# A change to a kernel

A Trainium2 kernel in Tile. Each change is traced through the code before it is run; then its result is given, and at the end why.

## The inputs

From the reference program:

~~~python
D_MODEL = 1024
BATCH = 1
SEQ = 256
DEPTH = 2
CTX_LEN = 256
GRID_W = 64
N_MIXERS = 2
N_HEADS = 8
HEAD_DIM = 64
V_DIM = 2 * HEAD_DIM
QK_WIDTH = N_HEADS * 2 * HEAD_DIM
V_WIDTH = N_HEADS * V_DIM
ROPE_THETA = 10000.0
ROPE_PAIRS = HEAD_DIM // 4
N_FOURIER_GROUPS = 4
FOURIER_GROUP = D_MODEL // N_FOURIER_GROUPS
D_FF = 2816
N_MOD = 9
Q_BLOCK = 128
EPS = 1e-6
N_ATTN_LAYERS = (DEPTH + N_MIXERS - 1) // N_MIXERS
N_FOURIER_LAYERS = DEPTH // N_MIXERS
kernel_name = "hybrid_diffattn_fnet_macaron_dit_block"
_drawn_inputs = setup_inputs
def setup_inputs(seed: int = 0) -> dict:
    key = jax.random.key(seed)
    ks = jax.random.split(key, 24)
    nrm = jax.random.normal
    f32 = jnp.float32
    NA, NF = N_ATTN_LAYERS, N_FOURIER_LAYERS
    return {
        "x": nrm(ks[0], (BATCH, SEQ, D_MODEL), f32),
        "c": nrm(ks[1], (BATCH, D_MODEL), f32),
        "ctx": nrm(ks[2], (BATCH, CTX_LEN, D_MODEL), f32),
        "c_ctx": nrm(ks[3], (D_MODEL,), f32),
        "norm_g": 1.0 + 0.05 * nrm(ks[4], (DEPTH, 3, D_MODEL), f32),
        "w_mod": 0.5 * nrm(ks[5], (DEPTH, D_MODEL, N_MOD * D_MODEL), f32) * D_MODEL ** -0.5,
        "b_mod": 0.01 * nrm(ks[6], (DEPTH, N_MOD * D_MODEL), f32),
        "ffn1_w_gu": nrm(ks[7], (DEPTH, D_MODEL, 2 * D_FF), f32) * D_MODEL ** -0.5,
        "ffn1_w_d": nrm(ks[8], (DEPTH, D_FF, D_MODEL), f32) * D_FF ** -0.5,
        "ffn2_w_gu": nrm(ks[9], (DEPTH, D_MODEL, 2 * D_FF), f32) * D_MODEL ** -0.5,
        "ffn2_w_d": nrm(ks[10], (DEPTH, D_FF, D_MODEL), f32) * D_FF ** -0.5,
        "attn_w_qkv": nrm(ks[11], (NA, D_MODEL, 2 * QK_WIDTH + V_WIDTH), f32) * D_MODEL ** -0.5,
        "attn_w_o": nrm(ks[12], (NA, V_WIDTH, D_MODEL), f32) * V_WIDTH ** -0.5,
        "attn_q_g": 1.0 + 0.05 * nrm(ks[13], (NA, HEAD_DIM), f32),
        "attn_k_g": 1.0 + 0.05 * nrm(ks[14], (NA, HEAD_DIM), f32),
        "attn_lam_q1": 0.1 * nrm(ks[15], (NA, HEAD_DIM), f32),
        "attn_lam_k1": 0.1 * nrm(ks[16], (NA, HEAD_DIM), f32),
        "attn_lam_q2": 0.1 * nrm(ks[17], (NA, HEAD_DIM), f32),
        "attn_lam_k2": 0.1 * nrm(ks[18], (NA, HEAD_DIM), f32),
        "attn_sub_g": 1.0 + 0.05 * nrm(ks[19], (NA, V_DIM), f32),
        "fourier_w": nrm(ks[20], (NF, D_MODEL, D_MODEL), f32) * D_MODEL ** -0.5,
    }
def setup_inputs(seed=0):
    import zlib
    import numpy as np
    out = dict(_drawn_inputs(seed))
    spreads = {}
    factors = {'norm_g': 2.694,
     'b_mod': 3.318,
     'attn_q_g': 8.0,
     'attn_k_g': 8.0,
     'attn_lam_q1': 6.559,
     'attn_lam_k1': 8.0,
     'attn_lam_q2': 6.974,
     'attn_lam_k2': 8.0,
     'attn_sub_g': 4.837}
    for name, (base, spread) in spreads.items():
        noise = np.random.default_rng([zlib.crc32(name.encode()), seed]).standard_normal(out[name].shape)
        drawn = base * np.exp(spread * noise) if base else spread * noise
        out[name] = __import__('jax').numpy.asarray(drawn.astype(out[name].dtype))
    for name, factor in factors.items():
        out[name] = (out[name] * factor).astype(out[name].dtype)
    return out
~~~

## The kernel

This version passes the check below.

~~~python
from contextlib import ExitStack, contextmanager, nullcontext
import concourse.bass as bass
import concourse.tile as tile
from concourse import mybir
from concourse.masks import make_identity
from concourse._compat import with_exitstack
F32 = mybir.dt.float32
F32R = mybir.dt.float32r
I32 = mybir.dt.int32
AF = mybir.ActivationFunctionType
ALU = mybir.AluOpType
AX = mybir.AxisListType
P = 128
D = 1024
KT = D // P
NT = 256
DFF = 2816
JT = DFF // P
JH = JT // 2
NH = 8
HD = 64
EPS = 1e-6
LAMBDA_INIT = 0.8 - 0.6 * 1.0
SLICES = ((0, 6), (6, 12), (12, 17), (17, 22))
ADA_SPLIT = 4
ROOM_GU0 = 5.6
ROOM_D0 = 2.2
ROOM1 = 0.75
AHEAD = 60
NFIRST = 3
ABUFS = 2
URGENT = 200
PE_ORDER = False
QPIECES = 2
MORE1 = dict(raw=1, whi=1, wlo=1)
MORE2 = dict(raw=1, whi=1, wlo=1)
TSIM = True
C_COND = 0
C_NG = C_COND + 2 * KT
C_BM = C_NG + 6 * KT
C_SG = C_BM + 2 * 72
C_END = C_SG + 1
R_QG, R_KG, R_LQ1, R_LK1, R_LQ2, R_LK2 = range(0, 6 * HD, HD)
T_COS = 0
T_SIN = T_COS + 2 * HD
T_FD = T_SIN + 2 * HD
NFD = 258
T_TD = T_FD + 2 * NFD
T_END = T_TD + 2 * 3 * NT
@with_exitstack
def tile_kernel(ctx: ExitStack, tc, xyT, small, rows, tables, w_mod0, w_mod, w_gu, w_d0, w_d, w_qkv, w_o, w_f, out):
    nc = tc.nc
    V, S, G, PE = nc.vector, nc.scalar, nc.gpsimd, nc.tensor
    const = ctx.enter_context(tc.tile_pool(name="const", bufs=1))
    raws = ctx.enter_context(tc.tile_pool(name="raws", bufs=3))
    whi = ctx.enter_context(tc.tile_pool(name="whi", bufs=2))
    wlo = ctx.enter_context(tc.tile_pool(name="wlo", bufs=2))
    work = ctx.enter_context(tc.tile_pool(name="work", bufs=2))
    tiny = ctx.enter_context(tc.tile_pool(name="tiny", bufs=4))
    psA = ctx.enter_context(tc.tile_pool(name="psA", bufs=2, space=bass.MemoryType.PSUM))
    psB = ctx.enter_context(tc.tile_pool(name="psB", bufs=2, space=bass.MemoryType.PSUM))
    psC = ctx.enter_context(tc.tile_pool(name="psC", bufs=2, space=bass.MemoryType.PSUM))
    def pB(name):
        return psB.tile([P, 512], F32, tag="psB", name=name)
    def pC(name):
        return psC.tile([P, 512], F32, tag="psC", name=name)
    def pA(name):
        return psA.tile([P, 2, 512], F32, tag="psA", name=name)
    def split(hi, lo, src):
        S.copy(hi, src)
        V.tensor_sub(lo, src, hi.bitcast(F32))
    class Ring:
        def __init__(self, pool, tag, dtype):
            self.base, self.tag, self.dtype = [pool] * pool_bufs[tag], tag, dtype
            self.extra, self.i = [], 0
        def tile(self, name):
            slots = self.base + self.extra
            pool = slots[self.i % len(slots)]
            self.i += 1
            return pool.tile([P, 2048], self.dtype, tag=self.tag, name=f"{self.tag}_{name}")
    pool_bufs = {"raw": 3, "whi": 2, "wlo": 2}
    rings = {"raw": Ring(raws, "raw", F32), "whi": Ring(whi, "whi", F32R), "wlo": Ring(wlo, "wlo", F32R)}
    @contextmanager
    def more_buffers(name, **counts):
        with ExitStack() as st:
            for tag, n in counts.items():
                pool = st.enter_context(tc.tile_pool(name=f"{name}_{tag}", bufs=n))
                rings[tag].extra = [pool] * n
            yield
            for tag in counts:
                rings[tag].extra = []
    def unit(ap, cols, name, pieces=1):
        with tc.high_priority(offset=AHEAD):
            raw = rings["raw"].tile(name)
            nc.sync.dma_start(raw[:, :cols], ap)
            hi, lo = rings["whi"].tile(name), rings["wlo"].tile(name)
            for i in range(pieces):
                c = slice(i * cols // pieces, (i + 1) * cols // pieces)
                split(hi[:, c], lo[:, c], raw[:, c])
        return hi, lo
    def mm3(ps, sh, sl, mh, ml, start, stop):
        PE.matmul(ps, sh, mh, start=start, stop=False)
        PE.matmul(ps, sh, ml, start=False, stop=False)
        PE.matmul(ps, sl, mh, start=False, stop=stop)
    def rsqrt(y, v, t):
        V.tensor_scalar(y.bitcast(I32), v.bitcast(I32), -0.5, 1597463007.0, op0=ALU.mult, op1=ALU.add)
        for _ in range(3):
            V.tensor_mul(t, y, y)
            V.scalar_tensor_tensor(t, t, -0.5, v, op0=ALU.mult, op1=ALU.mult)
            V.scalar_tensor_tensor(y, t, 1.5, y, op0=ALU.add, op1=ALU.mult)
    sm = const.tile([P, C_END], F32, name="sm")
    nc.sync.dma_start(sm, small)
    xy = const.tile([P, KT, 2 * NT], F32, name="xy")
    for i in range(4):
        S.dma_start(xy[:, 2 * i:2 * i + 2], xyT[:, 2 * i:2 * i + 2])
    ident = const.tile([P, P], F32, name="ident")
    make_identity(nc, ident)
    rw = const.tile([P, 2 * HD], F32, name="rw")
    G.dma_start(rw, rows[:, :2 * HD].partition_broadcast(P))
    ones = const.tile([P, P], F32, name="ones")
    V.memset(ones, 1.0)
    cs = const.tile([P, KT, 2], F32, name="cs")
    S.activation(cs, sm[:, C_COND:C_NG].rearrange("p (s k) -> p k s", s=2), AF.Silu)
    mod = const.tile([P, 2, 2, 9, KT], F32, name="mod")
    amul = const.tile([P, 2, 2, 3, KT], F32, name="amul")
    def first_products(dt, spool):
        raw = rings["raw"].tile(f"m0{dt}")
        nc.sync.dma_start(raw, w_mod0[dt])
        ps = pA(f"psr{dt}")[:, 0]
        for k in range(KT):
            PE.matmul(ps[:2, :256], cs[:, k, :], raw[:, k * 256:(k + 1) * 256], start=k == 0, stop=k == KT - 1)
        row = spool.tile([P, 256], F32, tag="row", name=f"mrow{dt}", bufs=4)
        S.copy(row[:2, :256], ps[:2, :256])
        return row
    def first_columns(dt, row):
        pt = pC(f"pst{dt}")
        for m in range(2):
            PE.matmul(pt[:, 2 * m:2 * m + 2], row[:2, m * P:(m + 1) * P], ident[:2, :2], start=True, stop=True)
        first_finish(dt, pt[:, 0:4].rearrange("p (m s) -> p m s", m=2))
    def first_finish(dt, col):
        for m in range(2):
            c = C_BM + m * KT + dt
            V.tensor_scalar_add(mod[:, 0, :, m, dt], col[:, m], sm[:, c:c + 1])
        c = C_NG + dt
        V.tensor_scalar(amul[:, 0, :, 0, dt], mod[:, 0, :, 1, dt], 1.0, sm[:, c:c + 1], op0=ALU.add, op1=ALU.mult)
    def products(w, c, out_col, pool):
        junk = pool.tile([P, D], F32, tag="junk", name="junk")
        V.scalar_tensor_tensor(junk, w, 1.0, c, op0=ALU.mult, op1=ALU.mult, accum_out=out_col)
    def conditions(pool, name):
        sb = pool.tile([P, 2, D], F32, name=name)
        nc.sync.dma_start(sb, rows[:, 6 * HD:].rearrange("o (s d) -> o s d", s=2).partition_broadcast(P))
        S.activation(sb, sb, AF.Silu)
        return sb
    def ada_steps(pool, sb, todo):
        sb = sb()
        for layer, m, streams in todo:
            col = tiny.tile([P, 2, KT], F32, tag="mcols", name=f"mcols_{layer}_{m}", bufs=2)
            for q in range(4):
                raw = rings["raw"].tile(f"m{layer}{m}{q}")
                nc.sync.dma_start(raw, w_mod[layer * 9 + m - 2, q])
                for i in range(2):
                    dt = 2 * q + i
                    for s in range(streams):
                        products(raw[:, i * D:(i + 1) * D], sb[:, s], col[:, s, dt:dt + 1], pool)
                if q == 3:
                    w = m // 3
                    b0 = C_BM + layer * 72 + m * KT
                    for s in range(streams):
                        V.tensor_add(mod[:, layer, s, m], col[:, s], sm[:, b0:b0 + KT])
                        if m % 3 == 1:
                            g0 = C_NG + (layer * 3 + w) * KT
                            V.scalar_tensor_tensor(amul[:, layer, s, w], mod[:, layer, s, m], 1.0, sm[:, g0:g0 + KT],
                                                   op0=ALU.add, op1=ALU.mult)
                        elif m % 3 == 2 and w != 1:
                            V.tensor_scalar_mul(mod[:, layer, s, m], mod[:, layer, s, m], 0.5)
                yield 2.3 * streams
    def sumsq(acc, dt, sl, eng=G):
        if dt == 0:
            S.activation(acc[:, sl], xy[:, dt, sl], AF.Square)
        else:
            sq = work.tile([P, 512], F32, tag="sq", name="sq")
            S.activation(sq[:, sl], xy[:, dt, sl], AF.Square)
            eng.tensor_add(acc[:, sl], acc[:, sl], sq[:, sl])
    def rstd_cols(acc, sl, name):
        nt = NT // P
        ps = pB(f"ss_{name}")
        for t in range(nt):
            PE.matmul(ps[:, t:t + 1], acc[:, sl.start + t * P:sl.start + (t + 1) * P], ones[:, 0:1],
                      start=True, stop=True)
        v = tiny.tile([P, nt], F32, tag="nv", name=f"nv_{name}", bufs=2)
        t_ = tiny.tile([P, nt], F32, tag="nt", name=f"nt_{name}", bufs=2)
        rc = tiny.tile([P, nt], F32, tag="rc", name=f"rc_{name}", bufs=2)
        V.tensor_scalar(v, ps[:, :nt], 1.0 / D, EPS, op0=ALU.mult, op1=ALU.add)
        rsqrt(rc, v, t_)
        return rc
    def finish_rstd(acc, sl, name):
        with tc.high_priority(offset=URGENT):
            return finish_rstd_(acc, sl, name)
    def finish_rstd_(acc, sl, name):
        rc = rstd_cols(acc, sl, name)
        ps = pB(f"rb_{name}")
        for t in range(NT // P):
            PE.matmul(ps[:, t * P:(t + 1) * P], rc[:, t:t + 1].to_broadcast([P, P]), ident, start=True, stop=True)
        r = work.tile([P, NT], F32, tag="rstd", name=f"rstd_{name}", bufs=2)
        S.copy(r, ps[:, :NT])
        return r
    def new_acc(name):
        return work.tile([P, 512], F32, tag="ssacc", name=f"ssacc_{name}", bufs=1)
    SX, SY = slice(0, NT), slice(NT, 2 * NT)
    xop_hi = const.tile([P, KT, 2 * NT], F32R, name="xop_hi")
    xop_lo = const.tile([P, KT, 2 * NT], F32R, name="xop_lo")
    def modulated(layer, w, s, r, dt):
        sl = (SX, SY)[s]
        h = work.tile([P, 512], F32, tag="hh", name="hmod")
        sh = mod[:, layer, s, 3 * w, dt:dt + 1]
        V.scalar_tensor_tensor(h[:, :NT], xy[:, dt, sl], amul[:, layer, s, w, dt:dt + 1], r, op0=ALU.mult, op1=ALU.mult)
        S.activation(xop_hi[:, dt, sl], h[:, :NT], AF.Identity, bias=sh)
        V.scalar_tensor_tensor(xop_lo[:, dt, sl], h[:, :NT], sh, xop_hi[:, dt, sl].bitcast(F32),
                               op0=ALU.add, op1=ALU.subtract)
    def scaled_shift(layer, w):
        sh = mod[:, layer, 0, 3 * w].unsqueeze(2).to_broadcast([P, KT, 2])
        split(xop_hi[:, :, NT:NT + 2], xop_lo[:, :, NT:NT + 2], sh)
    def scaled(layer, w, dt):
        a = amul[:, layer, 0, w, dt:dt + 1]
        S.activation(xop_hi[:, dt, :NT], xy[:, dt, :NT], AF.Copy, scale=a)
        V.scalar_tensor_tensor(xop_lo[:, dt, :NT], xy[:, dt, :NT], a, xop_hi[:, dt, :NT].bitcast(F32),
                               op0=ALU.mult, op1=ALU.subtract)
    def gate_up(layer, f, j, n, rstd, h_hi, h_lo, jj, fpool):
        nn = n if rstd is None else NT + 2
        hi, lo = unit(w_gu[layer, f, j], 2048, f"gu{layer}{f}{j}")
        ps = pA(f"gu_{layer}_{f}_{j}")
        for part in range(2):
            for k in range(KT):
                c = k * 256 + part * P
                mm3(ps[:, part, :nn], hi[:, c:c + P], lo[:, c:c + P], xop_hi[:, k, :nn], xop_lo[:, k, :nn],
                    k == 0, k == KT - 1)
        sg = work.tile([P, 512], F32, tag="sg", name="sg")
        h = work.tile([P, 512], F32, tag="hh", name="hh")
        if rstd is None:
            S.activation(sg[:, :n], ps[:, 0, :n], AF.Silu)
            V.tensor_mul(h[:, :n], sg[:, :n], ps[:, 1, :n])
        else:
            shw = tiny.tile([P, 2], F32, tag="shw", name="shw")
            S.copy(shw, ps[:, :, NT])
            gu = fpool.tile([P, 2, NT], F32, tag="gus", name="gus", bufs=2)
            V.tensor_mul(gu, ps[:, :, :NT], rstd.unsqueeze(1).to_broadcast([P, 2, NT]))
            S.activation(sg[:, :n], gu[:, 0, :], AF.Silu, bias=shw[:, 0:1])
            V.scalar_tensor_tensor(h[:, :n], gu[:, 1, :], shw[:, 1:2], sg[:, :n], op0=ALU.add, op1=ALU.mult)
        split(h_hi[:, jj, :], h_lo[:, jj, :], h[:, :n])
    def down(layer, f, dt, sl, hi, lo, c0, h_hi, h_lo, cnt):
        n = sl.stop - sl.start
        ps = (pB, pC)[dt % 2](f"dn_{layer}_{f}_{dt}_{sl.start}")
        for jj in range(cnt):
            c = c0 + jj * P
            mm3(ps[:, :n], hi[:, c:c + P], lo[:, c:c + P], h_hi[:, jj, sl], h_lo[:, jj, sl], jj == 0, jj == cnt - 1)
        for s in range(2):
            so = (SX, SY)[s]
            if sl.start <= so.start and so.stop <= sl.stop:
                V.scalar_tensor_tensor(xy[:, dt, so], ps[:, so.start - sl.start:so.stop - sl.start],
                                       mod[:, layer, s, 6 * f + 2, dt:dt + 1], xy[:, dt, so],
                                       op0=ALU.mult, op1=ALU.add)
    def ffn(layer, f, rstd, fpool, after, step):
        for half in range(2):
            h_hi = fpool.tile([P, JH, NT], F32R, tag="h_hi", name=f"h_hi_{layer}_{f}_{half}")
            h_lo = fpool.tile([P, JH, NT], F32R, tag="h_lo", name=f"h_lo_{layer}_{f}_{half}")
            for jj in range(JH):
                gate_up(layer, f, half * JH + jj, NT, rstd, h_hi, h_lo, jj, fpool)
                if half + jj > 1:
                    step(ROOM1)
            for dt in range(KT):
                hi, lo = unit(w_d[layer * 2 + f - 1, half, dt], JH * P, f"d{layer}{f}{half}{dt}")
                down(layer, f, dt, SX, hi, lo, 0, h_hi, h_lo, JH)
                if half == 1:
                    after(dt)
                step(ROOM1)
    class Steps:
        def __init__(self, gen):
            self.gen, self.due = gen, 0.0
        def __call__(self, room):
            self.due += room
            while self.due > 0:
                cost = next(self.gen, None)
                if cost is None:
                    return
                self.due -= cost
        def rest(self):
            for _ in self.gen:
                pass
    acc = new_acc("l0f0")
    with tc.tile_pool(name="start", bufs=1) as spool, more_buffers("x0", raw=2):
        xr = spool.tile([P, KT, 2 * NT], F32, name="xr")
        rows_ = {dt: first_products(dt, spool) for dt in range(NFIRST)}
        for i in range(KT):
            sumsq(acc, i, slice(0, 2 * NT), V)
        for s, sl in enumerate((SX, SY)):
            r0 = finish_rstd(acc, sl, f"l0f0{s}")
            V.tensor_mul(xr[:, :, sl], xy[:, :, sl], r0.unsqueeze(1).to_broadcast([P, KT, NT]))
        for dt in range(KT):
            if NFIRST <= dt + 2 < KT:
                rows_[dt + 2] = first_products(dt + 2, spool)
            first_columns(dt, rows_[dt])
            h = work.tile([P, 512], F32, tag="hh", name="hmod")
            for s, sl in enumerate((SX, SY)):
                V.tensor_scalar(h[:, sl], xr[:, dt, sl], amul[:, 0, s, 0, dt:dt + 1], mod[:, 0, s, 0, dt:dt + 1],
                                op0=ALU.mult, op1=ALU.add)
            split(xop_hi[:, dt], xop_lo[:, dt], h)
    acc = new_acc("l0a")
    with more_buffers("x1", **MORE1), tc.tile_pool(name="f00", bufs=1) as fpool, \
            tc.tile_pool(name="ada0", bufs=1) as apool:
        steps = Steps(ada_steps(apool, lambda: conditions(apool, "sb1"), [(0, m, 2) for m in (2, 3, 4)] + [(0, m, 1) for m in (5, 6, 7, 8)]
                                + [(1, m, 1) for m in range(0, ADA_SPLIT)]))
        for i, (a, b) in enumerate(SLICES):
            cnt = b - a
            h_hi = fpool.tile([P, 6, 2 * NT], F32R, tag="h_hi", name=f"h_hi_0{i}")
            h_lo = fpool.tile([P, 6, 2 * NT], F32R, tag="h_lo", name=f"h_lo_0{i}")
            for jj in range(cnt):
                gate_up(0, 0, a + jj, 2 * NT, None, h_hi, h_lo, jj, fpool)
                if a + jj > 0:
                    steps(ROOM_GU0)
            last = i == len(SLICES) - 1
            units = []
            for u in range(4):
                cols = 2 * cnt * P
                src = w_d0[u, 2 * P * a * P:2 * P * b * P].rearrange("(p c) -> p c", p=P)
                units.append(unit(src, cols, f"d0{i}{u}"))
                if last and u == 2:
                    continue
                for sl in ((SY, SX) if last and u == 3 else (slice(0, 2 * NT),)):
                    for uu in ((2, 3) if last and u == 3 else (u,)):
                        hi, lo = units[uu]
                        for d2 in range(2):
                            dt = 2 * uu + d2
                            down(0, 0, dt, sl, hi, lo, d2 * cnt * P, h_hi, h_lo, cnt)
                            if last:
                                sumsq(acc, dt, sl)
                    if last and u == 3:
                        r1 = finish_rstd(acc, sl, f"l0a{sl.start}")
                        for dt in range(KT):
                            modulated(0, 1, sl.start // NT, r1, dt)
                if not last:
                    steps(ROOM_D0)
        steps.rest()
    with tc.tile_pool(name="att", bufs=1) as ap1, tc.tile_pool(name="att2", bufs=2) as ap2:
        tb = work.tile([P, 512], F32, tag="sg", name="tb")
        G.dma_start(tb[:, :T_FD], tables[:, :T_FD])
        G.dma_start(tb[:, T_FD:], rows[:, 2 * HD:6 * HD].partition_broadcast(P))
        lt = tiny.tile([P, 2], F32, tag="lt", name="lt", bufs=2)
        for i, (a, b) in enumerate(((R_LQ1, R_LK1), (R_LQ2, R_LK2))):
            pr = work.tile([P, 512], F32, tag="hh", name="lam_pr")
            a, b = (T_FD - 2 * HD + c for c in (a, b))
            V.tensor_mul(pr[:, :HD], tb[:, a:a + HD], tb[:, b:b + HD])
            V.reduce_sum(lt[:, i:i + 1], pr[:, :HD], axis=AX.X)
        le = tiny.tile([P, 2], F32, tag="le", name="le", bufs=2)
        S.activation(le, lt, AF.Exp)
        nlam = tiny.tile([P, 1], F32, tag="lam", name="nlam", bufs=1)
        V.scalar_tensor_tensor(nlam, le[:, 1:2], -LAMBDA_INIT, le[:, 0:1], op0=ALU.add, op1=ALU.subtract)
        sgl = tiny.tile([P, 1], F32, tag="sgl", name="sgl", bufs=1)
        V.tensor_scalar_mul(sgl, sm[:, C_SG:C_SG + 1], 1.0 - LAMBDA_INIT)
        rt = ap1.tile([P, 2, 2, 2, HD], F32, name="rt")
        for i, gcol in enumerate((R_QG, R_KG)):
            gv = rw[:, gcol:gcol + HD]
            g4 = gv.rearrange("p (a b e) -> p a b e", a=2, b=2)
            for t in range(2):
                V.tensor_mul(rt[:, i, 0, t], tb[:, T_COS + t * HD:T_COS + (t + 1) * HD], gv)
                sn = tb[:, T_SIN + t * HD:T_SIN + (t + 1) * HD].rearrange("p (a b e) -> p a b e", a=2, b=2)
                o4 = rt[:, i, 1, t].rearrange("p (a b e) -> p a b e", a=2, b=2)
                for b in range(2):
                    V.tensor_mul(o4[:, :, b, :], sn[:, :, b, :], g4[:, :, 1 - b, :])
        def project(c, toks, evac):
            hi, lo = unit(w_qkv[c], 2048, f"qkv{c}", QPIECES)
            for b in range(len(toks) // 2):
                ps = pC(f"pj_{c}{b}").rearrange("p (t n) -> p t n", t=2)
                for i in range(2):
                    t = toks[2 * b + i]
                    tsl = slice(t * P, (t + 1) * P)
                    for k in range(KT):
                        wh, wl = hi[:, k * 256:(k + 1) * 256], lo[:, k * 256:(k + 1) * 256]
                        xh, xl = xop_hi[:, k, tsl], xop_lo[:, k, tsl]
                        PE.matmul(ps[:, i], xh, wh, start=k == 0, stop=False)
                        PE.matmul(ps[:, i], xh, wl, start=False, stop=False)
                        PE.matmul(ps[:, i], xl, wh, start=False, stop=k == KT - 1)
                    if i == 1:
                        evac(b, ps)
                    yield
        def head_scale(ps, mean, name):
            v = tiny.tile([P, 8], F32, tag="qv", name=f"qv{name}")
            r = tiny.tile([P, 8], F32, tag="qr", name=f"qr{name}")
            t_ = tiny.tile([P, 8], F32, tag="qt", name=f"qt{name}")
            sq = work.tile([P, 512], F32, tag="sq", name="qsq")
            S.activation(sq, ps.rearrange("p t n -> p (t n)"), AF.Square)
            V.reduce_sum(v, sq.rearrange("p (c e) -> p c e", e=HD), axis=AX.X)
            V.tensor_scalar(v, v, mean / HD, EPS * mean, op0=ALU.mult, op1=ALU.add)
            rsqrt(r, v, t_)
            return r
        def rotate(dst, ps, which):
            p4 = ps.rearrange("p t (c e) -> p t c e", e=HD)
            for t in range(2):
                V.tensor_mul(dst[:, t], p4[:, t], rt[:, which, 0, t].unsqueeze(1).to_broadcast([P, 4, HD]))
            m2 = work.tile([P, 512], F32, tag="sg", name="rot")
            for t in range(2):
                p5 = p4[:, t].rearrange("p c (a b e) -> p c a b e", a=2, b=2)
                o5 = m2[:, t * 256:(t + 1) * 256].rearrange("p (c a b e) -> p c a b e", c=4, a=2, b=2)
                sn = rt[:, which, 1, t].rearrange("p (a b e) -> p a b e", a=2, b=2)
                for b in range(2):
                    V.tensor_mul(o5[:, :, :, b, :], p5[:, :, :, 1 - b, :],
                                 sn[:, :, b, :].unsqueeze(1).to_broadcast([P, 4, 2, 16]))
            d = dst.rearrange("p t c e -> p (t c e)")
            ROTENG.tensor_add(d, d, m2)
        ROTENG = G
        KTOK = (2, 3, 0, 1)
        def projections(g):
            kr = ap2.tile([P, 4, 4, HD], F32, tag="kr", name=f"kr{g}")
            def k_evac(b, ps):
                r = head_scale(ps, 1.0, f"k{g}{b}")
                k3 = kr[:, 2 * b:2 * b + 2].rearrange("p t c e -> p (t c) e")
                if b == 0:
                    V.tensor_mul(k3, ps.rearrange("p t (c e) -> p (t c) e", e=HD),
                                 rw[:, R_KG:R_KG + HD].unsqueeze(1).to_broadcast([P, 8, HD]))
                else:
                    rotate(kr[:, 2:4], ps, 1)
                ROTENG.tensor_mul(k3, k3, r.unsqueeze(2).to_broadcast([P, 8, HD]))
            yield from project(4 + g, KTOK, k_evac)
            qr = ap2.tile([P, 2, 4, HD], F32, tag="qr", name=f"qr{g}")
            def q_evac(b, ps):
                r = head_scale(ps, float(HD), f"q{g}")
                rotate(qr, ps, 0)
                q3 = qr.rearrange("p t c e -> p (t c) e")
                ROTENG.tensor_mul(q3, q3, r.unsqueeze(2).to_broadcast([P, 8, HD]))
            yield from project(g, (0, 1), q_evac)
            v_hi = ap2.tile([P, 4, 256], F32R, tag="v_hi", name=f"v_hi{g}")
            v_lo = ap2.tile([P, 4, 256], F32R, tag="v_lo", name=f"v_lo{g}")
            yield from project(8 + g, KTOK, lambda b, ps: split(v_hi[:, 2 * b:2 * b + 2], v_lo[:, 2 * b:2 * b + 2], ps))
            todo[g] = kr, qr, v_hi, v_lo
        on_hi = ap1.tile([P, NH, NT], F32R, name="on_hi")
        on_lo = ap1.tile([P, NH, NT], F32R, name="on_lo")
        def attend(g, kr, qr, v_hi, v_lo):
            def transposed(src, ntok, h, nm):
                ps = pB(f"{nm}T{g}{h}")
                for t in range(ntok):
                    PE.transpose(ps[:, t * P:(t + 1) * P], src[:, t, 2 * h:2 * h + 2].rearrange("p c e -> p (c e)"),
                                 ident)
                hi = ap2.tile([P, ntok * P], F32R, tag=f"{nm}_hi", name=f"{nm}_hi{g}{h}")
                lo = ap2.tile([P, ntok * P], F32R, tag=f"{nm}_lo", name=f"{nm}_lo{g}{h}")
                split(hi, lo, ps[:, :ntok * P])
                return hi, lo
            s0 = tiny.tile([P, 2, 2], F32, tag="s0", name=f"s0{g}", bufs=2)
            def scores(h, qt):
                k_hi, k_lo, q_hi, q_lo = kq[h]
                sl = slice(qt * P, (qt + 1) * P)
                ps = pA(f"s{g}{h}{qt}")
                for c in range(2):
                    cp = slice(c * HD, (c + 1) * HD)
                    mm3(ps[:, c], q_hi[cp, sl], q_lo[cp, sl], k_hi[cp, :], k_lo[cp, :], True, True)
                mx = tiny.tile([P, 2], F32, tag="mx", name="mx")
                V.reduce_max(mx, ps, axis=AX.X, negate=True)
                p = ap2.tile([P, 2, 512], F32, tag="p", name="p", bufs=2)
                s1 = tiny.tile([P, 1], F32, tag="s1", name="s1")
                sums = (s0[:, h, qt:qt + 1], s1)
                for c in (1, 0):
                    S.activation(p[:, c], ps[:, c], AF.Exp, bias=mx[:, c:c + 1], accum_out=sums[c])
                r1_ = tiny.tile([P, 1], F32, tag="r1", name="r1", bufs=2)
                V.reciprocal(r1_, s1)
                V.tensor_scalar(r1_, r1_, sums[0], nlam, op0=ALU.mult, op1=ALU.mult)
                V.scalar_tensor_tensor(p[:, 0], p[:, 1], r1_, p[:, 0], op0=ALU.mult, op1=ALU.add)
                return p
            def weights_t(h, qt, p, a):
                sl = slice(qt * P, (qt + 1) * P)
                ps = pB(f"aT{g}{h}{qt}")
                for kt in range(4):
                    PE.transpose(ps[:, kt * P:(kt + 1) * P], p[:, 0, kt * P:(kt + 1) * P], ident)
                split(a[0][:, :, sl], a[1][:, :, sl], ps.rearrange("p (k q) -> p k q", q=P))
            def new_a():
                return [ap2.tile([P, 4, NT], F32R, tag=t, name=t, bufs=ABUFS) for t in ("a_hi", "a_lo")]
            def values(h, a, pso):
                es = slice(h * P, (h + 1) * P)
                for kt in range(4):
                    mm3(pso[:, h * NT:(h + 1) * NT], v_hi[:, kt, es], v_lo[:, kt, es], a[0][:, kt, :], a[1][:, kt, :],
                        kt == 0, kt == 3)
            kq = []
            for h in range(2):
                kq.append((*transposed(kr, 4, h, "k"), *transposed(qr, 2, h, "q")))
                yield
            p00 = scores(0, 0)
            yield
            p01 = scores(0, 1)
            yield
            a = new_a()
            weights_t(0, 0, p00, a)
            p10 = scores(1, 0)
            yield
            weights_t(0, 1, p01, a)
            p11 = scores(1, 1)
            yield
            pso = pB(f"o{g}")
            b = new_a()
            weights_t(1, 0, p10, b)
            values(0, a, pso)
            yield
            weights_t(1, 1, p11, b)
            yield
            values(1, b, pso)
            yield
            oT = work.tile([P, 512], F32, tag="hh", name="oT")
            sq = work.tile([P, 512], F32, tag="sq", name="osq")
            S.activation(sq, pso, AF.Square)
            S.copy(oT, pso)
            psn = pB(f"on{g}")
            for i in range(4):
                PE.matmul(psn[:, i:i + 1], sq[:, i * P:(i + 1) * P], ones[:, 0:1], start=True, stop=True)
            s0f = s0.rearrange("p h t -> p (h t)")
            ov = tiny.tile([P, 4], F32, tag="ov", name="ov", bufs=2)
            ot = tiny.tile([P, 4], F32, tag="ot", name="ot", bufs=2)
            orr = tiny.tile([P, 4], F32, tag="orr", name="orr", bufs=2)
            V.scalar_tensor_tensor(ov, s0f, EPS, s0f, op0=ALU.mult, op1=ALU.mult)
            V.scalar_tensor_tensor(ov, psn[:, :4], 1.0 / P, ov, op0=ALU.mult, op1=ALU.add)
            rsqrt(orr, ov, ot)
            yield
            psr = pB(f"or{g}")
            for i in range(4):
                PE.matmul(psr[:, i * P:(i + 1) * P], orr[:, i:i + 1].to_broadcast([P, P]), ident, start=True, stop=True)
            V.scalar_tensor_tensor(oT, oT, sgl, psr, op0=ALU.mult, op1=ALU.mult)
            o3 = oT.rearrange("p (h n) -> p h n", h=2)
            split(on_hi[:, 2 * g:2 * g + 2], on_lo[:, 2 * g:2 * g + 2], o3)
        def wo(c0, h0, nh, each):
            starts = list(range(c0, c0 + KT * nh * P, 2048))
            units = []
            for dt in range(KT):
                ps = (pC if nh == 6 else (pB, pC)[dt % 2])(f"wo{c0}{dt}")
                for h in range(nh):
                    blk = dt * nh + h
                    while len(units) <= min(blk // 16 + 1, len(starts) - 1):
                        c = starts[len(units)]
                        units.append(unit(w_o[:, c:c + 2048], 2048, f"wo{c}", QPIECES))
                    hi, lo = units[blk // 16]
                    c = blk % 16 * P
                    mm3(ps[:, :NT], hi[:, c:c + P], lo[:, c:c + P], on_hi[:, h0 + h], on_lo[:, h0 + h],
                        h == 0, h == nh - 1)
                V.scalar_tensor_tensor(xy[:, dt, :NT], ps[:, :NT], mod[:, 0, 0, 5, dt:dt + 1], xy[:, dt, :NT],
                                       op0=ALU.mult, op1=ALU.add)
                each(dt)
                yield
        acc = new_acc("l0f1")
        def last(dt):
            scaled(0, 2, dt)
            sumsq(acc, dt, SX)
        todo = [None] * 4
        def together(*gens):
            gens = list(gens)
            while gens:
                for it in list(gens):
                    if next(it, gens) is gens:
                        gens.remove(it)
        together(projections(0))
        with tc.manual_schedule(engines={mybir.EngineType.PE}) if PE_ORDER else nullcontext():
            for g in range(4):
                together(attend(g, *todo[g]), projections(g + 1) if g < 3 else wo(0, 0, 6, lambda dt: None))
        scaled_shift(0, 2)
        together(wo(KT * 6 * P, 6, 2, last))
    def run_ffn(layer, f, acc, fpool, nxt, step):
        r = finish_rstd(acc, SX, f"l{layer}f{f}")
        acc2 = new_acc(f"after{layer}{f}")
        def after(dt):
            if dt == 0 and nxt[1] != 1:
                scaled_shift(*nxt)
            scaled(*nxt, dt)
            sumsq(acc2, dt, SX)
        ffn(layer, f, r, fpool, after, step)
        return acc2
    with more_buffers("x2", **MORE2), tc.tile_pool(name="f01", bufs=1) as fpool, \
            tc.tile_pool(name="ada1", bufs=1) as apool:
        steps = Steps(ada_steps(apool, lambda: conditions(apool, "sb2"), [(1, m, 1) for m in range(ADA_SPLIT, 9)]))
        acc = run_ffn(0, 1, acc, fpool, (1, 0), steps)
        acc = run_ffn(1, 0, acc, fpool, (1, 1), steps)
        steps.rest()
    with tc.tile_pool(name="fou", bufs=1) as fp:
        fd_hi = fp.tile([P, 2, NFD], F32R, name="fd_hi")
        fd_lo = fp.tile([P, 2, NFD], F32R, name="fd_lo")
        tf = fp.tile([P, T_END - T_FD], F32, name="tf")
        nc.sync.dma_start(tf, tables[:, T_FD:])
        split(fd_hi, fd_lo, tf[:, :T_TD - T_FD].rearrange("p (a b) -> p a b", a=2))
        td_hi = fp.tile([P, 2, 3, NT], F32R, name="td_hi")
        td_lo = fp.tile([P, 2, 3, NT], F32R, name="td_lo")
        split(td_hi, td_lo, tf[:, T_TD - T_FD:].rearrange("p (a b c) -> p a b c", a=2, b=3))
        f_hi = fp.tile([P, 4, 2, NT], F32R, name="f_hi")
        f_lo = fp.tile([P, 4, 2, NT], F32R, name="f_lo")
        cols = ((1, NFD // 2 + 1, 2), (0, NFD // 2, 1))
        sf_hi = fp.tile([P, 2, 4], F32R, name="sf_hi")
        sf_lo = fp.tile([P, 2, 4], F32R, name="sf_lo")
        split(sf_hi, sf_lo, mod[:, 1, 0, 3].rearrange("p (g k) -> p k g", k=2))
        psc = pB("fshift")
        for i, (c0, _, _) in enumerate(cols):
            for kk in range(2):
                mm3(psc[:, 4 * i:4 * i + 4], fd_hi[:, kk, c0:c0 + P], fd_lo[:, kk, c0:c0 + P],
                    sf_hi[:, kk], sf_lo[:, kk], kk == 0, kk == 1)
        fsh = tiny.tile([P, 2, 4], F32, tag="fsh", name="fsh", bufs=1)
        V.tensor_scalar_mul(fsh, psc[:, :8].rearrange("p (i g) -> p i g", i=2), 16.0)
        rc = rstd_cols(acc, SX, "l1m")
        for g in range(4):
            z_hi = fp.tile([P, 2, NFD], F32R, tag="z_hi", name="z_hi", bufs=2)
            z_lo = fp.tile([P, 2, NFD], F32R, tag="z_lo", name="z_lo", bufs=2)
            for t in range(2):
                ps = pB(f"z{g}{t}")
                tsl = slice(t * P, (t + 1) * P)
                for kk in range(2):
                    mm3(ps[:, :NFD], xop_hi[:, 2 * g + kk, tsl], xop_lo[:, 2 * g + kk, tsl],
                        fd_hi[:, kk], fd_lo[:, kk], kk == 0, kk == 1)
                S.activation(z_hi[:, t], ps[:, :NFD], AF.Copy, scale=rc[:, t:t + 1])
                V.scalar_tensor_tensor(z_lo[:, t], ps[:, :NFD], rc[:, t:t + 1], z_hi[:, t].bitcast(F32),
                                       op0=ALU.mult, op1=ALU.subtract)
            ps = pA(f"f{g}")
            for i, (c0, s0_, sg_) in enumerate(cols):
                for t in range(2):
                    mm3(ps[:, i, :NT], z_hi[:, t, c0:c0 + P], z_lo[:, t, c0:c0 + P],
                        td_hi[:, t, 0], td_lo[:, t, 0], t == 0, False)
                for t in range(2):
                    mm3(ps[:, i, :NT], z_hi[:, t, s0_:s0_ + P], z_lo[:, t, s0_:s0_ + P],
                        td_hi[:, t, sg_], td_lo[:, t, sg_], False, t == 1)
            V.tensor_add(ps[:, :, 0], ps[:, :, 0], fsh[:, :, g])
            split(f_hi[:, g], f_lo[:, g], ps[:, :, :NT])
        acc = new_acc("l1f1")
        scaled_shift(1, 2)
        for u in range(4):
            hi, lo = unit(w_f[u], 2048, f"wf{u}")
            for d2 in range(2):
                dt = u * 2 + d2
                ps = pB(f"wf{dt}")
                for k in range(8):
                    c = k * 256 + d2 * P
                    mm3(ps[:, :NT], hi[:, c:c + P], lo[:, c:c + P], f_hi[:, k // 2, k % 2], f_lo[:, k // 2, k % 2],
                        k == 0, k == 7)
                V.scalar_tensor_tensor(xy[:, dt, :NT], ps[:, :NT], mod[:, 1, 0, 5, dt:dt + 1], xy[:, dt, :NT],
                                       op0=ALU.mult, op1=ALU.add)
                scaled(1, 2, dt)
                sumsq(acc, dt, SX)
    with more_buffers("x4", **MORE2), tc.tile_pool(name="f11", bufs=1) as fpool:
        r = finish_rstd(acc, SX, "l1f1")
        ffn(1, 1, r, fpool, lambda dt: nc.sync.dma_start(out[:, dt, :], xy[:, dt, :NT]), lambda room: None)
def _tables():
    import numpy as np
    f32 = np.float32
    pairs = HD // 4
    row = np.repeat(np.arange(NT // 64, dtype=f32), 64)
    col = np.tile(np.arange(64, dtype=f32), NT // 64)
    inv = f32(10000.0) ** (-(np.arange(pairs, dtype=f32) / f32(pairs)))
    inv = inv.astype(f32)
    ang = np.stack([row[:, None] * inv, col[:, None] * inv], axis=1).astype(f32)
    cos, sin = np.cos(ang), np.sin(ang)
    cosx = np.stack([cos, cos], axis=2).reshape(NT, HD)
    sinx = np.stack([-sin, sin], axis=2).reshape(NT, HD)
    n = np.arange(NT)
    ang = 2.0 * np.pi * (np.outer(n, n) % NT) / NT
    c, s = np.cos(ang) / 16.0, np.sin(ang) / 16.0
    order = [128] + list(range(1, 128)) + [0]
    zero = np.zeros((NT, 1))
    fd = np.concatenate([c[:, order], zero, s[:, 1:128], zero], axis=1)
    td = np.stack([c, s, -s], axis=1)
    def part(a):
        return a.reshape(2, P, -1).transpose(1, 0, 2).reshape(P, -1)
    return np.concatenate([part(cosx), part(sinx), part(fd), part(td)], axis=1).astype(f32)
def kernel(x, c, ctx, c_ctx, norm_g, w_mod, b_mod, ffn1_w_gu, ffn1_w_d, ffn2_w_gu, ffn2_w_d, attn_w_qkv, attn_w_o,
           attn_q_g, attn_k_g, attn_lam_q1, attn_lam_k1, attn_lam_q2, attn_lam_k2, attn_sub_g, fourier_w):
    import numpy as np
    import concourse.bacc as bacc
    from concourse.bass_utils import run_bass_kernel_spmd
    A = np.asarray
    cat, con = np.concatenate, np.ascontiguousarray
    def ptile(a):
        a = A(a).reshape(-1, KT, P)
        return a.transpose(2, 0, 1).reshape(P, -1)
    xy = cat([A(x)[0], A(ctx)[0]], axis=0).T.reshape(KT, P, 2 * NT).transpose(1, 0, 2)
    small = cat([ptile(A(c)[0]), ptile(c_ctx), ptile(norm_g), A(b_mod).reshape(2, 72, P).transpose(2, 0, 1).reshape(P, -1),
                 A(attn_sub_g)[0].reshape(P, 1)], axis=1)
    rows = cat([A(v)[0] for v in (attn_q_g, attn_k_g, attn_lam_q1, attn_lam_k1, attn_lam_q2, attn_lam_k2)]
               + [A(c)[0], A(c_ctx)])[None]
    wm = A(w_mod).reshape(2, KT, P, 9, KT, P)
    wm0 = wm[0, :, :, :2].transpose(3, 1, 0, 2, 4).reshape(KT, P, 2048)
    wmr = wm.transpose(0, 3, 4, 5, 1, 2).reshape(18, 4, 2, P, D)[2:].transpose(0, 1, 3, 2, 4).reshape(16, 4, P, 2048)
    gu = np.stack([A(ffn1_w_gu), A(ffn2_w_gu)], axis=1)
    gu = gu.reshape(2, 2, KT, P, 2, JT, P).transpose(0, 1, 5, 3, 2, 4, 6).reshape(2, 2, JT, P, 2048)
    wd = np.stack([A(ffn1_w_d), A(ffn2_w_d)], axis=1)
    wd0 = wd[0, 0].reshape(JT, P, 4, 2, P)
    wd0 = cat([wd0[a:b].transpose(2, 1, 3, 0, 4).reshape(4, -1) for a, b in SLICES], axis=1)
    wd = wd.reshape(4, 2, JH, P, KT, P)[1:].transpose(0, 1, 4, 3, 2, 5).reshape(3, 2, KT, P, JH * P)
    wq = A(attn_w_qkv)[0].reshape(KT, P, 12, 256).transpose(2, 1, 0, 3).reshape(12, P, 2048)
    wo = A(attn_w_o)[0].reshape(NH, P, KT, P)
    wo = cat([wo[:6].transpose(1, 2, 0, 3).reshape(P, -1), wo[6:].transpose(1, 2, 0, 3).reshape(P, -1)], axis=1)
    order = []
    for g in range(4):
        order += [g * 256 + i for i in [*range(1, 128), 0]]
        order += [g * 256 + i for i in [128, *range(255, 128, -1)]]
    wf = A(fourier_w)[0][order].reshape(KT, P, 4, 256).transpose(2, 1, 0, 3).reshape(4, P, 2048)
    ins = {"xyT": xy, "small": small, "rows": rows, "tables": _tables(), "w_mod0": wm0, "w_mod": wmr, "w_gu": gu,
           "w_d0": wd0, "w_d": wd,
           "w_qkv": wq, "w_o": wo, "w_f": wf}
    nc = bacc.Bacc("TRN2", target_bir_lowering=False, num_devices=1)
    arrays, args = {}, []
    for name, a in ins.items():
        a = con(a)
        arrays[f"in_{name}"] = a
        args.append(nc.dram_tensor(f"in_{name}", a.shape, mybir.dt.from_np(a.dtype), kind="ExternalInput").ap())
    args.append(nc.dram_tensor("out_t", (P, KT, NT), F32, kind="ExternalOutput").ap())
    with tile.TileContext(nc, schedule_with_timeline_sim=TSIM) as tc:
        tile_kernel(tc, *args)
    r = run_bass_kernel_spmd(nc, [arrays], core_ids=[0])
    o = r.results[0]["out_t"]
    return con(o.transpose(2, 1, 0).reshape(1, NT, D))
~~~

## The check

Each version is built for the chip and then run in the instruction-level simulator with its race detector on. The run must end, and the outputs must be finite and agree with the reference within bounds. A version can fail by a data race, a semaphore race, a deadlock, NaN or inf, wrong values, a read of memory that it has not written, or a refusal by the build. The simulator fills memory that was never written with NaN and refuses most reads of bytes that still belong to an earlier tile. Tile gives a tile its slot at its first write; tiles of one tag take their slots in the order in which the code first writes them, while other ready work may be reordered; a deadlock over slots is found when the kernel is built.

## Change 1, to the kernel above

~~~diff
--- before.py
+++ after.py
@@ -29,6 +29,9 @@
 AHEAD = 60
 NFIRST = 3
 ABUFS = 2
+TPOOL = "psB"
+SLOTS = (2, 3, 4, 5, 7, 8, 10, 11, 12, 13, 15)
+SLOTS3 = (2, 3, 4, 5, 6, 7, 8, 9, 10, 12, 14)
 URGENT = 200
 PE_ORDER = False
 QPIECES = 2
@@ -405,11 +408,13 @@
                     V.tensor_mul(o5[:, :, :, b, :], p5[:, :, :, 1 - b, :],
                                  sn[:, :, b, :].unsqueeze(1).to_broadcast([P, 4, 2, 16]))
             d = dst.rearrange("p t c e -> p (t c e)")
-            ROTENG.tensor_add(d, d, m2)
-        ROTENG = G
+            G.tensor_add(d, d, m2)
         KTOK = (2, 3, 0, 1)
-        def projections(g):
+        kqr, vals = [None] * 4, [None] * 4
+        def project_k(g):
             kr = ap2.tile([P, 4, 4, HD], F32, tag="kr", name=f"kr{g}")
+            qr = ap2.tile([P, 2, 4, HD], F32, tag="qr", name=f"qr{g}")
+            kqr[g] = kr, qr
             def k_evac(b, ps):
                 r = head_scale(ps, 1.0, f"k{g}{b}")
                 k3 = kr[:, 2 * b:2 * b + 2].rearrange("p t c e -> p (t c) e")
@@ -418,24 +423,27 @@
                                  rw[:, R_KG:R_KG + HD].unsqueeze(1).to_broadcast([P, 8, HD]))
                 else:
                     rotate(kr[:, 2:4], ps, 1)
-                ROTENG.tensor_mul(k3, k3, r.unsqueeze(2).to_broadcast([P, 8, HD]))
+                G.tensor_mul(k3, k3, r.unsqueeze(2).to_broadcast([P, 8, HD]))
             yield from project(4 + g, KTOK, k_evac)
-            qr = ap2.tile([P, 2, 4, HD], F32, tag="qr", name=f"qr{g}")
+        def project_q(g):
+            qr = kqr[g][1]
             def q_evac(b, ps):
                 r = head_scale(ps, float(HD), f"q{g}")
                 rotate(qr, ps, 0)
                 q3 = qr.rearrange("p t c e -> p (t c) e")
-                ROTENG.tensor_mul(q3, q3, r.unsqueeze(2).to_broadcast([P, 8, HD]))
+                G.tensor_mul(q3, q3, r.unsqueeze(2).to_broadcast([P, 8, HD]))
             yield from project(g, (0, 1), q_evac)
+        def project_v(g):
             v_hi = ap2.tile([P, 4, 256], F32R, tag="v_hi", name=f"v_hi{g}")
             v_lo = ap2.tile([P, 4, 256], F32R, tag="v_lo", name=f"v_lo{g}")
+            vals[g] = v_hi, v_lo
             yield from project(8 + g, KTOK, lambda b, ps: split(v_hi[:, 2 * b:2 * b + 2], v_lo[:, 2 * b:2 * b + 2], ps))
-            todo[g] = kr, qr, v_hi, v_lo
         on_hi = ap1.tile([P, NH, NT], F32R, name="on_hi")
         on_lo = ap1.tile([P, NH, NT], F32R, name="on_lo")
-        def attend(g, kr, qr, v_hi, v_lo):
+        def attend(g):
+            kr, qr = kqr[g]
             def transposed(src, ntok, h, nm):
-                ps = pB(f"{nm}T{g}{h}")
+                ps = (pB if TPOOL == "psB" else pC)(f"{nm}T{g}{h}")
                 for t in range(ntok):
                     PE.transpose(ps[:, t * P:(t + 1) * P], src[:, t, 2 * h:2 * h + 2].rearrange("p c e -> p (c e)"),
                                  ident)
@@ -472,6 +480,7 @@
             def new_a():
                 return [ap2.tile([P, 4, NT], F32R, tag=t, name=t, bufs=ABUFS) for t in ("a_hi", "a_lo")]
             def values(h, a, pso):
+                v_hi, v_lo = vals[g]
                 es = slice(h * P, (h + 1) * P)
                 for kt in range(4):
                     mm3(pso[:, h * NT:(h + 1) * NT], v_hi[:, kt, es], v_lo[:, kt, es], a[0][:, kt, :], a[1][:, kt, :],
@@ -491,11 +500,11 @@
             weights_t(0, 1, p01, a)
             p11 = scores(1, 1)
             yield
-            pso = pB(f"o{g}")
             b = new_a()
             weights_t(1, 0, p10, b)
+            yield
+            pso = pB(f"o{g}")
             values(0, a, pso)
-            yield
             weights_t(1, 1, p11, b)
             yield
             values(1, b, pso)
@@ -543,19 +552,32 @@
         def last(dt):
             scaled(0, 2, dt)
             sumsq(acc, dt, SX)
-        todo = [None] * 4
-        def together(*gens):
-            gens = list(gens)
-            while gens:
-                for it in list(gens):
-                    if next(it, gens) is gens:
-                        gens.remove(it)
-        together(projections(0))
-        with tc.manual_schedule(engines={mybir.EngineType.PE}) if PE_ORDER else nullcontext():
+        def fill():
+            yield from project_k(0)
+            yield from project_q(0)
             for g in range(4):
-                together(attend(g, *todo[g]), projections(g + 1) if g < 3 else wo(0, 0, 6, lambda dt: None))
+                yield from project_v(g)
+                if g < 3:
+                    yield from project_k(g + 1)
+                    yield from project_q(g + 1)
+            yield from wo(0, 0, 6, lambda dt: None)
+        filler = fill()
+        tasks = [None] * 4
+        for _ in range(6):
+            next(filler)
+        for slot in range(50):
+            for g in range(4):
+                when = SLOTS3 if g == 3 else SLOTS
+                for _ in range(when.count(slot - 10 * g)):
+                    if tasks[g] is None:
+                        tasks[g] = attend(g)
+                    next(tasks[g], None)
+            next(filler, None)
+        for _ in filler:
+            pass
         scaled_shift(0, 2)
-        together(wo(KT * 6 * P, 6, 2, last))
+        for _ in wo(KT * 6 * P, 6, 2, last):
+            pass
     def run_ffn(layer, f, acc, fpool, nxt, step):
         r = finish_rstd(acc, SX, f"l{layer}f{f}")
         acc2 = new_acc(f"after{layer}{f}")
~~~

### Trace

1. Hunks in order.
 - Constants: `TPOOL`, `SLOTS` (11 numbers) and `SLOTS3` (11 numbers) are added.
 - `rotate`, `k_evac` and `q_evac`: `ROTENG` becomes `G`, on SBUF tiles `kr`, `qr`, `m2` and `r`.
 - `projections` splits into `project_k`, `project_q` and `project_v`, passing tiles through `kqr` and `vals` (tags `kr`, `qr`, `v_hi`, `v_lo`, two slots each).
 - `attend(g)` reads `kqr[g]` at its start. `transposed` picks psB or psC. `values` reads `vals[g]` late.
 - `pso = pB(...)` and `values(0, a, pso)` move past a yield (tag psB, two banks).
 - `together` is replaced by one `fill()` stream and a 50-slot loop. This moves the order of `on_hi`/`on_lo` accesses.

2. `ROTENG` to `G`. The old line was `ROTENG = G`, so the engine is the same. The operands of `G.tensor_add(d, d, m2)` are SBUF tiles, while the PSUM reads in `rotate` stay on `V`. GpSimd touches no PSUM here.

3. `TPOOL = "psB"` makes `transposed` call `pB`, as before. No bank changes.

4. Yield counts of the filler. In `project` the `yield` sits inside `for i in range(2)`, after `if i == 1: evac(b, ps)`. With `KTOK` of four tokens there are 2 x 2 = 4 yields. With `(0, 1)` there are 2. So `project_k` takes 4 calls, `project_q` 2 and `project_v` 4. `wo` yields once per `dt`, 8 times.

5. The first six calls, `for _ in range(6): next(filler)`, cover k(0) and q(0). The sixth returns after `q_evac`, so `kr0` and `qr0` are fully written in code order before slot 0. `kqr[0]` is also set.

6. The filler call at the end of each slot:
 - slots 0-3 v(0), 4-7 k(1), 8-9 q(1);
 - slots 10-13 v(1), 14-17 k(2), 18-19 q(2);
 - slots 20-23 v(2), 24-27 k(3), 28-29 q(3);
 - slots 30-33 v(3), then slot 34 is `wo(0, 0, 6, ...)` with `dt` = 0, and slot 41 is `dt` = 7.

7. Calls of `attend`, numbered n1 to n11: n1 and n2 are the transposes for h = 0, 1; n3 and n4 are scores(0,0) and (0,1); n5 is weights_t(0,0) and scores(1,0); n6 is weights_t(0,1) and scores(1,1); n7 is weights_t(1,0); n8 is `pso`, values(0) and weights_t(1,1); n9 is values(1); n10 is the norm up to `rsqrt(orr, ov, ot)`; n11 is `psr` and `split(on_hi[:, 2 * g:2 * g + 2], ...)`. That is 11, matching both tuples.

8. Are `kr`, `qr` and `v` written before they are read? For g = 0, n1 is at slot 2 and k and q are done. For g = 1, n1 is at slot 12, and q(1) finished at slot 9. For g = 3, n1 is at slot 32, and q(3) finished at slot 29. `vals[g]` is complete at slot 10g + 3; n8 runs at 10g + 11, or at 39 for g = 3 against a finish at 33. Every one of these reads follows its write.

9. Slots of reused tags. `kr(2)` is first written from slot 15, when k(2) evacuates its first pair, and `kr0` was last read at slot 3. `v_hi(2)` starts at slot 20 and `v_hi(0)` was last read at n9, slot 12. `a_hi`/`a_lo`: `b` of g is last read at slot 10g + 12 and the next `new_a` comes at 10g + 17. Tag `p`: p11 is last read at n8 (slot 11) and the next p00 is at slot 14. No late reader is left behind.

10. psB with two banks. Slot 11 has `o{g}` and `aT{g}11` live together. At slot 12 `values(1, b, pso)` is emitted first, because g runs upwards, and then group g + 1 asks for `kT` and `qT`. Can that be a circular wait? `o{g}` is released by `S.activation(sq, pso, ...)` and `S.copy(oT, pso)` at n10; neither needs `kT` or `qT`. The bank of `aT` frees after its split. At n10 `psn` comes after `pso`'s readers in code, and for its data `psr` needs only `psn`'s consumers. The allocation order has no cycle.

11. Now `on_hi` and `on_lo`. Their only writer is n11 of each g, for heads 2g and 2g + 1. n11 falls at slot 15 (g = 0), 25 (g = 1), 20 + 15 = 35 (g = 2) and 30 + 14 = 44 (g = 3). The first reader is `wo(0, 0, 6, ...)`, whose loop `for h in range(nh)` uses `on_hi[:, h0 + h], on_lo[:, h0 + h]` for h = 0..5, all inside one call.

12. By step 6, `dt` = 0 of that `wo` is emitted at slot 34. Does group 2 reach n11 by then? At slot 34 the test is `SLOTS.count(34 - 20)`: 14 is not in `(…, 12, 13, 15)`, so group 2 has only completed n10 (slot 33). Group 3 runs n3 in that slot (34 - 30 = 4). Then `next(filler, None)` issues the matmuls of heads 4 and 5 for `dt` = 0. The split that writes `on_hi[:, 4:6]` and `on_lo[:, 4:6]` is emitted one slot later, at 35.

13. Could the scheduler put the write first? Dependencies are tracked from the order in which the code emits accesses, so the later split becomes a write after the read and must wait for the matmul. Nothing makes the matmul wait for the split. In the former code `together(attend(3, ...), wo(...))` began only after `attend(2, ...)` had been exhausted, which supplied that order; the removed loop took it away.

14. What lies in those bytes? `on_hi` is one tile of `ap1`, bufs=1, whose slot is taken at the write by group 0. Heads 4 and 5 (2 x 256 x 4 = 2048 bytes per partition in each of the two tiles) have not been written under this tile. They hold NaN fill, or bytes of pools such as `f00` and `ada0` that have closed. The simulator refuses the latter; the former would be a read of unwritten memory.

15. Remaining places. `wo` for `dt` = 1 at slot 35 comes after the task loop of slot 35 and reads written heads. The final `wo(KT * 6 * P, 6, 2, last)` follows slot 44, so heads 6 and 7 are present.

16. Weighing. One fault stands, and it depends on emission order fixed by Python counters, so it occurs on every schedule: `wo` `dt` = 0 at slot 34 reads heads 4 and 5 before their first write at slot 35. Any NaN would follow from that read. The forecast is a read of unwritten or foreign bytes.

Verdict before the run: it reads memory that it has not written, or goes out of bounds (chance of passing: 3 in 100).

### Result

The version read memory that it had not written, or went out of bounds.

~~~text
RuntimeError: Attempt to read data for sbuf tensor on_hi_3054 (id: 435) accessed memory that's potentially conflicting with
  - raw_gu0019_2457 (line 83, id: 365)
~~~

## Trying a fix

Step 12 names the fault. The refused tensor `on_hi_3054` (id 435) is what `wo` reads at slot 34, one slot before group 2 writes heads 4 and 5. `raw_gu0019_2457` (id 365), from line 83, is the earlier weight tile whose bytes lie there.

~~~diff
--- before.py
+++ after.py
@@ -561,4 +561,5 @@
                     yield from project_k(g + 1)
                     yield from project_q(g + 1)
+            yield
             yield from wo(0, 0, 6, lambda dt: None)
         filler = fill()
~~~

The bare `yield` uses up slot 34, so `dt` = 0 is emitted at slot 35, after the task loop there has run group 2's n11; all six heads are then written. `dt` = 7 moves to slot 42, inside the 50 slots, and no tile is added. The remaining risk is a second fault hidden behind the first. A pass is likely. Chance of passing: 90 in 100.

The patched version passed the check.

The run bears the cause out: with the bare `yield`, `wo` starts after group 2's last step in emission order and the refusal is gone (the patched version was not run on a chip). The patch cures the fault. It gives up slot 34 as a filler slot and moves that `wo` one slot later against group 3. Changing the 15 in `SLOTS` to 14 is another place by the count, untested.

## Why change 1 failed

The deciding rule is how Tile tracks accesses, not a fact of the chip: the order in which the code emits them defines the dependency, so a read emitted before the write never waits for it. A chip would compute wrong values (not run): the `dt` = 0 sums would use another tile's bytes.

The trace in hindsight. Steps 6, 11 and 12 decided it, and step 13 correctly ruled out a scheduler rescue.

Step 9 has one slip. "the next `new_a` comes at 10g + 17" is false for g = 2: `SLOTS3` puts n5 of group 3 at 36, which is 10g + 16. It does not affect the conclusion, since the earlier reader ends at 32.

Step 14 left open NaN fill or older bytes; the message settles it as older bytes, of a `raw` tile rather than one from its examples `f00` and `ada0`. That tile likely sat in the extra raw slot of the closed `x1` buffers.

To carry over. When a change interleaves Python generators by slot counters, count the slot of every write against the first read of the bytes that it fills, including the last group and the order inside one slot.
